# A change to a kernel

A Trainium2 kernel in raw Bass. Each change is traced through the code before it is run; then its result is given, and at the end why.

## The inputs

From the reference program:

~~~python
D_MODEL = 1024
BATCH = 1
SEQ = 512
DEPTH = 2
CHUNK = 64
N_EVEN = (DEPTH + 1) // 2
N_ODD = DEPTH // 2
LRU_WIDTH = 512
LRU_BLOCKS = 8
LRU_BLOCK = LRU_WIDTH // LRU_BLOCKS
LRU_CONV = 4
LRU_C = 8.0
SB_HEADS = 8
SB_HEAD_DIM = 64
SB_WIDTH = SB_HEADS * SB_HEAD_DIM
SB_QBLOCK = 128
EVEN_IN = 2 * LRU_WIDTH + 3 * SB_WIDTH
EVEN_MIX = LRU_WIDTH + SB_WIDTH
SW_HEADS = 16
SW_KV_HEADS = 4
SW_GROUPS = SW_HEADS // SW_KV_HEADS
SW_HEAD_DIM = 64
SW_WINDOW = 128
SW_WINDOW_CHUNKS = SW_WINDOW // CHUNK
ODD_IN = (SW_HEADS + 2 * SW_KV_HEADS) * SW_HEAD_DIM
ROPE_THETA = 10000.0
D_FF = 2816
FFN_CONV = 3
RMS_EPS = 1e-6
kernel_name = "hybrid_rglru_stickbreak_swa_convffn"
~~~

The reference program's inputs, by name, type and shape:

~~~text
x: float32 [1, 512, 1024]
positions: int32 [1, 512]
even_w_in: float32 [1, 1024, 2560]
even_conv_w: float32 [1, 4, 512]
even_conv_b: float32 [1, 512]
lru_w_a: float32 [1, 8, 64, 64]
lru_b_a: float32 [1, 8, 64]
lru_w_x: float32 [1, 8, 64, 64]
lru_b_x: float32 [1, 8, 64]
lru_lambda: float32 [1, 512]
even_w_out: float32 [1, 1024, 1024]
odd_w_qkv: float32 [1, 1024, 1536]
odd_sinks: float32 [1, 16]
odd_w_o: float32 [1, 1024, 1024]
ffn_w_up: float32 [2, 1024, 5632]
ffn_conv_w: float32 [2, 3, 5632]
ffn_conv_b: float32 [2, 5632]
ffn_w_down: float32 [2, 2816, 1024]
norm_mix_pre: float32 [2, 1024]
norm_mix_post: float32 [2, 1024]
norm_ffn_pre: float32 [2, 1024]
norm_ffn_post: float32 [2, 1024]
~~~

## The kernel

This version passes the check below. Parts that the changes do not touch are left out, as marked.

~~~python
from contextlib import ExitStack
import numpy as np
import concourse.bass as bass
from concourse import mybir
F32 = mybir.dt.float32
F32R = mybir.dt.float32r
BF16 = mybir.dt.bfloat16
I32 = mybir.dt.int32
ALU = mybir.AluOpType
ACT = mybir.ActivationFunctionType
AX = mybir.AxisListType
P = 128
T = 512
D = 1024
DT = D // P
TT = T // P
LRU = 512
LT = LRU // P
HD = 64
SB_HEADS = 8
PAIRS = SB_HEADS // 2
# ... lines 22 to 27 left out
SCALE = HD ** -0.5
# ... lines 29 to 61 left out
U_V = U_QKV + 2
# ... lines 63 to 94 left out
def build(nc, io, out):
    es = ExitStack()
    def sem(name):
        return es.enter_context(nc.semaphore(name))
    base = (nc.sbuf_base + 31) // 32 * 32
    where = [base]
    def at(name, shape, dt, offset):
        return nc.alloc_sbuf_tensor_at(name, shape, dt, offset=offset)
# ... lines 103 to 109 left out
    def place(name, shape, dt):
        t = at(name, shape, dt, where[0])
# ... lines 112 to 114 left out
    for s in range(RING):
        w_lo.append(at(f"w_lo{s}", [P, UK, 2, P], F32R, where[0]))
        w_raw.append(place(f"w_raw{s}", [P, UK, 2, P], F32))
        w_hi.append(place(f"w_hi{s}", [P, UK, 2, P], F32R))
    x = place("x", [P, DT, T], F32)
    m_at = where[0]
    m = at("m", [P, DT, T], F32, m_at)
    hx_hi = place("hx_hi", [P, DT, T], F32R)
    hx_lo_f32 = at("hx_lo_f32", [P, DT, T], F32, where[0])
# ... lines 124 to 128 left out
    tri_r, ones_r, ident_r, mask_r = (const_r[:, P * i:P * i + P] for i in range(4))
    vec = place("vec", [P, V_ROWS0 + 2 * V_ROWSF], F32)
    nlam = place("nlam", [P, LT], F32)
    plam = place("plam", [P, LT], F32)
    narrow = place("narrow", [P, 10, 8], F32)
    std = place("std", [P, TT], F32)
    rcol = place("rcol", [P, TT], F32)
    sink = place("sink", [P, 8], F32)
    nsink = place("nsink", [P, 8], F32)
    sink_row = place("sink_row", [P, 16], F32)
    rbc = place("rbc", [P, T], F32)
    tables_at = where[0]
    cos_t = place("cos_t", [P, T], F32)
    sin_t = place("sin_t", [P, T], F32)
    sumsq_at = where[0]
    sumsq = place("sumsq", [P, T], F32)
    tmp0 = where[0]
    ug = place("ug", [P, T], F32)
    uv = place("uv", [P, T], F32)
    cg = place("cg", [P, T], F32)
    cv = place("cv", [P, T], F32)
    begin_at(128)
    g0 = where[0]
    big0 = g0 + 320
    g_hi = place("g_hi", [P, FT, T], F32R)
    g_lo = place("g_lo", [P, FT, T], F32R)
    where[0] += big0 - g0
    assert where[0] <= nc.sbuf_usable_end, (where[0], nc.sbuf_usable_end)
    sq = [at(f"sq{b}", [P, T], F32, tmp0 + (0, 2, 3)[b] * T * 4) for b in range(3)]
    diag = at("diag", [P, TT, P], F32, tmp0 + T * 4)
    class big:
        at_ = big0
    def inbig(name, shape, dt):
        t = at(name, shape, dt, big.at_)
        big.at_ += size(shape, dt)
# ... lines 164 to 181 stand in the diff
    ya_hi = at("ya_hi", [P, LT, T], F32R, big.at_)
    lru_a = at("lru_a", [P, LT, T], F32, big.at_)
    lru_r = inbig("lru_r", [P, LT, T], F32)
    ya_lo = at("ya_lo", [P, LT, T], F32R, big.at_)
    lru_i = inbig("lru_i", [P, LT, T], F32)
    gr = at("gr", [P, LT, T], F32, big.at_)
    lru_th = inbig("lru_th", [P, LT, T], F32)
    x_in = at("x_in", [P, TT, D], F32, lru0)
    vrow = at("vrow", [P, 5, P], F32, lru0 + TT * D * 4)
    pos_i = at("pos_i", [P, T], I32, big.at_)
    assert big.at_ + T * 4 <= nc.sbuf_usable_end
    gate_w = at("gate_w", [P, 2, LT, P], F32, tables_at)
    ang, turns, angc = (at(n, [P, T], F32, big0 + (24 + i) * T * 4) for i, n in enumerate(("ang", "turns", "angc")))
    for layer in range(2):
        x_at = big0 + (1 + layer) * DT * T * 4
        w_lo.append(at(f"w_lo_x{layer}", [P, UK, 2, P], F32R, x_at))
        w_raw.append(at(f"w_raw_x{layer}", [P, UK, 2, P], F32, x_at))
        w_hi.append(at(f"w_hi_x{layer}", [P, UK, 2, P], F32R, x_at + DT * T * 4))
    for slots, t in ((w_lo, hx_lo), (w_raw, hx_lo_f32)):
        slots.append(t[:, :, HALF:T].rearrange("p k (b n) -> p k b n", b=2))
    big.at_ = big0
    y_hi = inbig("y_hi", [P, DT, T], F32R)
    y_lo = inbig("y_lo", [P, DT, T], F32R)
    mix0 = big.at_
    big.at_ = mix0
    qr = inbig("qr", [P, KV, NCH, 2, CHUNK], F32)
    kk = at("kk", [P, KV, T], F32, tmp0)
    assert tmp0 + KV * T * 4 <= big0
    v1 = inbig("v1", [P, TT, KV * HD], F32)
    v1s = inbig("v1s", [P, TT, KV * HD], F32)
    rp, rsw = [], []
    for i in range(2):
        if i:
            w_hi.append(at("w_hi_o", [P, UK, 2, P], F32R, big.at_))
        rp.append([inbig(f"rp{i}{b}", [P, T], F32) for b in range(2)])
        rsw.append([inbig(f"rsw{i}{b}", [P, T], F32) for b in range(2)])
    prob = [inbig(f"prob{b}", [P, 8, P], F32) for b in range(2)]
    probT = [inbig(f"probT{b}", [P, 8, P], F32) for b in range(2)]
    m_tok = at("m_tok", [P, TT, D], F32, m_at)
    x_tok = at("x_tok", [P, TT, D], F32, m_at + TT * D * 4)
    last_gain = at("last_gain", [P, D], F32, tables_at)
    ps = es.enter_context(nc.psum_tensor("ps", [P, 8 * T], F32))
    def bank(b, n=1):
        return ps[:, T * b:T * (b + n)]
# ... lines 226 to 255 left out
        return n if n < 4 else 6 + n % 2
    def gate_bank(g):
        return bank(g % 3)
    SB_OUT = 3
    def sb_set(h):
        return 3 * (h % 2)
    ident_in, warm_ready = sem("ident_in"), sem("warm_ready")
    const_in, vec_in, pos_in, gates_in, sink_in = (sem(n) for n in (
        "const_in", "vec_in", "pos_in", "gates_in", "sink_in"))
    x_loaded = [sem(f"x_loaded{q}") for q in range(4)]
    first_in = [sem(f"first_in{n}") for n in range(8)]
    first_hi, first_lo, pregain_in = sem("first_hi"), sem("first_lo"), sem("pregain_in")
    w_loaded = [sem(f"w_loaded{s}") for s in range(RING + 3)]
    w_hi_done, w_lo_done, unit_done, group_evac = (sem(n) for n in (
        "w_hi_done", "w_lo_done", "unit_done", "group_evac"))
    half_mm, half_evac = sem("half_mm"), sem("half_evac")
    zeroed, consts_cast, vec_mm, vec_done, xt_mm, xt_copied = (sem(n) for n in (
        "zeroed", "consts_cast", "vec_mm", "vec_done", "xt_mm", "xt_copied"))
    hx_hi_done, hx_ready, post_t, x_new, m_first = (sem(n) for n in (
        "hx_hi_done", "hx_ready", "post_t", "x_new", "m_first"))
    sq_done, sum_done, ms_mm, std_done, rcol_done, diag_done, bc_mm, rbc_done = (sem(n) for n in (
        "sq_done", "sum_done", "ms_mm", "std_done", "rcol_done", "diag_done", "bc_mm", "rbc_done"))
    psq_done, psum_done, pms_mm, pstd_done, prcol_done, pdiag_done, pbc_mm = (sem(n) for n in (
        "psq_done", "psum_done", "pms_mm", "pstd_done", "prcol_done", "pdiag_done", "pbc_mm"))
    ahalf_mm, ahalf_evac = sem("ahalf_mm"), sem("ahalf_evac")
    psq_last = sem("psq_last")
    setup_v, setup_a = sem("setup_v"), sem("setup_a")
    xc_center, xc_tap, gate_mm, gate_act, lru_act, lru_dve = (sem(n) for n in (
        "xc_center", "xc_tap", "gate_mm", "gate_act", "lru_act", "lru_dve"))
    y_hi_done, y_ready = sem("y_hi_done"), sem("y_ready")
    ya_hi_done, ya_ready, yb_hi_done, yb_ready = (sem(n) for n in ("ya_hi_done", "ya_ready", "yb_hi_done", "yb_ready"))
# ... lines 287 to 292 stand in the diff
    rope_raw, rope_tables, rope_cos, rope_mul, rope_done, v_shift, v_raw = (sem(n) for n in (
        "rope_raw", "rope_tables", "rope_cos", "rope_mul", "rope_done", "v_shift", "v_raw"))
    k_copied, sinkm_done = sem("k_copied"), sem("sinkm_done")
    s_mm, smax_done, negm_done, p_done, ex_done, sw_step, pn_done, pt_mm, pt_copied, o_mm = (sem(n) for n in (
        "s_mm", "smax_done", "negm_done", "p_done", "ex_done", "sw_step", "pn_done", "pt_mm", "pt_copied", "o_mm"))
    last_gain_in, xtok_mm, xtok_copied, mtok_mm, mtok_sq, mtok_done = (sem(n) for n in (
        "last_gain_in", "xtok_mm", "xtok_copied", "mtok_mm", "mtok_sq", "mtok_done"))
    tok_sum, tok_std, tok_rms, out_done, stored = (sem(n) for n in ("tok_sum", "tok_std", "tok_rms", "out_done", "stored"))
    PHASES = [U_IN, U_OUT[0], U_UP[0], U_DOWN[0], U_QKV, U_OUT[1], U_UP[1], U_DOWN[1]]
    FFN_TAPS = V_ROWS0
    def ffn_vec(layer, what, j):
        return FFN_TAPS + V_ROWSF * layer + 2 * FT * what + j
    def gain(which, layer, i):
        c = 16 * which + 8 * layer + i
        return vec[:, c:c + 1]
    def col(c):
        return vec[:, bass.ds(c, 1)] if not isinstance(c, int) else vec[:, c:c + 1]
    def tile_(t, i):
        return t[:, bass.ds(i, 1), :].rearrange("p a t -> p (a t)") if not isinstance(i, int) else t[:, i, :]
    def sw_kw(s, c):
        return HD if s % 2 == 0 and c == 0 else P
    def by_head(t):
        return t.rearrange("p (h c) -> p h c", h=2)
    def y_tokens(t, s):
        kv, hf = s // 2, s % 2
        return t[:, 2 * kv:2 * kv + 2, HALF * hf:HALF * hf + HALF].rearrange("p g (c t) -> p g c t", t=CHUNK)
    def values_out():
        return bank(O_BANK).rearrange("p (c g t) -> p g c t", c=4, g=2)
    def split_at(layer, u):
        return {0: u + 4, 1: None, 2: None}.get(u - U_UP[layer], u + 2)
    block = es.enter_context(nc.Block())
# ... lines 324 to 333 left out
    def _(sp_):
        def slot_free(u, i=None, per=0):
            if i is not None:
# ... lines 337 to 339 left out
        def load(u, src, dst=None):
            s = slot(u)
            sp_.dma_start(w_raw[s][:] if dst is None else dst, src).then_inc(w_loaded[s], 16)
        def cols(w, c0, n=2 * P):
            c = slice(c0, c0 + n) if isinstance(c0, int) else bass.ds(c0, n)
# ... lines 345 to 347 left out
        def load_cols(u, w, c0):
            slot_free(u)
            load(u, cols(w, c0), whole(slot(u)))
# ... lines 351 to 363 left out
        rows = [(io[n].rearrange("l (i c) -> (l i) c", c=P), 16) for n in ("norm_mix_post", "norm_ffn_pre", "norm_ffn_post")]
        rows.append((io["even_conv_w"][0].rearrange("k (i c) -> (k i) c", c=P), 16))
        rows.append((io["even_conv_b"][0].rearrange("(i c) -> i c", c=P), 4))
        rows.append((io["lru_b_a"][0].rearrange("(i a) c -> i (a c)", a=2), 4))
        rows.append((io["lru_b_x"][0].rearrange("(i a) c -> i (a c)", a=2), 4))
        rows.append((io["lru_lambda"][0].rearrange("(i c) -> i c", c=P), 4))
        for src, n in rows:
# ... lines 371 to 380 left out
        sp_.dma_start(pos_i[:], io["positions"][0:1, :].broadcast_to([P, T])).then_inc(pos_in, 16)
        sp_.dma_start(sink_row[:], io["odd_sinks"][0:1, :].broadcast_to([P, 16])).then_inc(sink_in, 16)
# ... lines 383 to 389 left out
        for layer in range(2):
            if layer == 1:
# ... lines 392 to 397 left out
                for j, c0 in enumerate((D, 0, D + KV * HD, 256)):
                    load_cols(U_QKV + j, w_qkv, c0)
# ... lines 400 to 404 left out
                for kv in range(KV):
                    a, b = kv % 2, 1 - kv % 2
                    sp_.dma_start(kk[HD * b:HD * b + HD, kv, :], kk[HD * a:HD * a + HD, kv, :]).then_inc(k_copied, 16)
# ... lines 408 to 416 left out
                sp_.dma_start(last_gain[:], io["norm_ffn_post"][1:2, :].broadcast_to([P, D])).then_inc(last_gain_in, 16)
# ... lines 418 to 456 left out
    def _(pool):
        pool.memset(gate_w[:], 0.0).then_inc(zeroed, 1)
        def pre_norm(p):
            for i in range(1, DT):
                pool.wait_ge(sq_done, DT * p + i + 1)
                if i == 1:
                    if p:
                        pool.wait_ge(pms_mm, 2 * p)
                    ins = pool.tensor_tensor(sumsq[:], sq[0][:], sq[1][:], ALU.add)
                else:
                    pool.wait_ge(sum_done, pre_sums(p) + i - 1)
                    ins = pool.tensor_tensor(sumsq[:], sumsq[:], sq[i % 2][:], ALU.add)
                ins.then_inc(sum_done, 1)
        def whole_sums(bi, n):
            for i in range(1, n):
                pool.wait_ge(psq_done, post_squares(bi) + i + 1)
                if i == 1:
                    pool.wait_ge(ms_mm, bi + 1)
                    ins = pool.tensor_tensor(sumsq[:], sq[0][:], sq[1][:], ALU.add)
                else:
                    pool.wait_ge(psum_done, post_sums(bi) + i - 1)
                    ins = pool.tensor_tensor(sumsq[:], sumsq[:], sq[i % 3][:], ALU.add)
                ins.then_inc(psum_done, 1)
        def half_sums(bi, h):
            for j in range(2):
                q = 2 + 3 * h + j
                pool.wait_ge(psq_done, post_squares(bi) + q + 1)
                for b in range(2):
                    pool.wait_ge(psum_done, post_sums(bi) + 1 + 5 * h + 2 * j + b)
                    pool.tensor_tensor(sumsq[:, tokens_of(h)], sumsq[:, tokens_of(h)], sq[q % 3][:, tokens_of(b)], ALU.add).then_inc(psum_done, 1)
        def last_sum(bi, h):
# ... lines 488 to 490 left out
            pool.tensor_tensor(sumsq[:, tokens_of(h)], sumsq[:, tokens_of(h)], sq[q % 3][:, 0:HALF], ALU.add).then_inc(psum_done, 1)
# ... lines 492 to 509 left out
    def _(act):
        def split_hi(u, k=UK, i=None, per=RING, cnt=0):
            s = slot(u)
            at_ = loaded_at(u)
            act.wait_ge(w_loaded[s], at_ if i is None else i * cnt + at_)
            act.activation(w_hi[s][:, 0:k], w_raw[s][:, 0:k], ACT.Copy).then_inc(w_hi_done, 1)
# ... lines 516 to 542 left out
        def first_split_hi(n):
            u, ks = first_piece(n)
            act.wait_ge(first_in[n], 16)
            act.activation(w_hi[u][:, ks], w_raw[u][:, ks], ACT.Copy).then_inc(piece_signal(n, first_hi, w_hi_done), 1)
# ... lines 547 to 556 left out
                first_split_hi(i)
            act.wait_ge(xt_copied, i - 1)
            square(0, i - 2, x[:, i - 2, :])
            act.wait_ge(xt_copied, i + 1)
            act.activation(hx_hi[:, i, :], x[:, i, :], ACT.Identity, scale=gain(0, 0, i)).then_inc(hx_hi_done, 1)
            if i % 2 == 0:
                first_split_hi(i + 1)
        for i in (DT - 2, DT - 1):
            square(0, i, x[:, i, :])
        split_hi(2)
        root(0)
        act.wait_ge(setup_v, 1)
        act.activation(narrow[:, 1, 0:LT], narrow[:, 0, 0:LT], ACT.Exp, scale=-1.0).then_inc(setup_a, 1)
        def sines():
            act.wait_ge(setup_v, 3)
            act.activation(sin_t[:], ang[:], ACT.Sin).then_inc(setup_a, 1)
            act.activation(cos_t[:], angc[:], ACT.Sin).then_inc(setup_a, 1)
        def z_of(h):
            return bank(sb_set(h), 3)[:, 0:SPAN]
        def sb_softplus(h):
            act.wait_ge(z_mm, h // 2 + 1)
            if h >= 2:
                act.wait_ge(cum_mm, h - 1)
            t = sp[h % 2]
            act.activation(t[:], z_of(h), ACT.Abs).then_inc(abs_done, 1)
            act.wait_ge(abs_done, h + 1)
            act.activation(t[:], t[:], ACT.Exp, scale=-1.0).then_inc(exp_done, 1)
            act.wait_ge(exp_done, h + 1)
            act.activation(t[:], t[:], ACT.Ln, bias=1.0).then_inc(ln_done, 1)
        def sb_hi(h):
            act.wait_ge(sp_done, h + 1)
# ... lines 588 to 593 stand in the diff
        def sb_out(p):
            act.wait_ge(av_mm, p + 1)
            act.activation(yb_hi[:, p, :], bank(SB_OUT), ACT.Copy).then_inc(yb_hi_done, 1)
        def center_tap(t):
            act.wait_ge(half_evac, 6 + t + 1)
            act.activation(xc[:, t, :], (ug, uv)[t % 2][:], ACT.Identity, scale=col(V_CONV + 12 + t),
                           bias=col(V_CONVB + t)).then_inc(xc_center, 1)
        def lru_gates():
            for t in range(LT):
                for b, (dst, bias) in enumerate(((lru_r, V_BA), (lru_i, V_BX))):
                    act.wait_ge(gate_mm, 2 * t + b + 1)
                    act.activation(dst[:, t, :], gate_bank(2 * t + b), ACT.Sigmoid, bias=col(bias + t)).then_inc(gate_act, 1)
            act.wait_ge(setup_v, 2)
            act.wait_ge(gate_act, 2 * LT)
            for t in range(LT):
                act.activation(lru_th[:, t, :], lru_r[:, t, :], ACT.Tanh, scale=plam[:, t:t + 1]).then_inc(lru_act, 1)
            act.preload_act_table_set("natural_log_exp_and_others")
        def lru_decays():
            act.wait_ge(lru_act, LT)
            for t in range(LT):
                act.activation(lru_a[:, t, :], lru_r[:, t, :], ACT.Exp, scale=nlam[:, t:t + 1]).then_inc(lru_act, 1)
        act.preload_act_table_set("natural_log_exp_and_others")
        act.wait_ge(vec_done, 2)
        split_hi(3)
        split_hi(4)
        for p in range(PAIRS):
            for e in range(2):
# ... lines 621 to 626 stand in the diff
            if p == 2:
                lru_decays()
            else:
                split_hi(5 + 2 * p)
            if p == 3:
                act.wait_ge(half_evac, 2 * N_IN)
                act.activation(gr[:], gr[:], ACT.Gelu_apprx_tanh).then_inc(lru_act, 1)
                act.preload_act_table_set("natural_log_exp_and_others")
            for e in range(2):
                sb_weights(2 * p + e)
            if p == 0:
                split_hi(6)
                center_tap(2)
                sb_out(0)
                center_tap(3)
            if p == 1:
                split_hi(8)
                sb_out(1)
                lru_gates()
            if p == 2:
                split_hi(9)
                act.wait_ge(lru_dve, 3)
                act.activation(lru_th[:], lru_th[:], ACT.Sqrt).then_inc(lru_act, 1)
                act.preload_act_table_set("natural_log_exp_and_others")
                sb_out(2)
                split_hi(10)
        act.wait_ge(lru_dve, 4 + LT + 1)
        act.activation(ya_hi[:], xc[:], ACT.Copy).then_inc(ya_hi_done, 1)
        sb_out(3)
        split_hi(12)
# ... lines 657 to 670 left out
        def half_out(bi, h, j, u):
            i = 3 if bi == 1 else 1 + j
            half_square(bi, h, j, u)
            act.activation(m[:, 2 * i:2 * i + 2, tokens_of(h)], halves(out_half_bank(u, h)),
                           ACT.Copy).then_inc(group_evac if h else ahalf_evac, 1)
        def raw(i):
# ... lines 677 to 680 left out
            for b in range(2):
                act.activation(halves(rp[i % 2][b][:]), out_tile(u, group_banks(group_of(u)), b), ACT.Copy,
# ... lines 683 to 717 left out
        def ffn_up(layer, j, u, i=None):
# ... lines 719 to 721 left out
            if i is not None or j or layer:
                act.wait_ge(prod_done, f)
            act.activation(cg[:], ug[:], ACT.Identity, scale=col(ffn_vec(layer, 2, j)), bias=col(ffn_vec(layer, 3, j))).then_inc(center, 1)
            act.wait_ge(group_evac, evacuated(g) if i is None else i * RING + evacuated(g))
            if i is not None or j or layer:
# ... lines 727 to 729 left out
            if v is not None:
# ... lines 731 to 734 left out
            act.activation(tile_(g_hi, j), cv[:], ACT.Copy).then_inc(g_hi_done, 1)
# ... lines 736 to 743 left out
        def last_down():
            n = len(WIDE_K)
            for half in range(2):
                for c in range(n):
# ... lines 748 to 753 left out
                    if half == 0 and c < 4:
                        for i in (2 * c, 2 * c + 1):
                            act.wait_ge(xtok_mm, i + 1)
                            act.activation(x_tok[:, :, P * i:P * i + P], bank(turn_bank(i)).rearrange("p (t c) -> p t c", c=P),
                                           ACT.Copy).then_inc(xtok_copied, 1)
# ... lines 759 to 791 left out
        for t in range(TT):
            c0 = T * group_banks(group_of(U_V)) + 256 * t
            act.activation(v1[:, t, :], ps[:, c0:c0 + 256], ACT.Identity, scale=rcol[:, t:t + 1]).then_inc(v_raw, 1)
# ... lines 795 to 809 left out
        def sw_copy(s, q):
# ... lines 811 to 813 left out
            act.activation(probT[s % 2][:, 4 * q:4 * q + 4, :], bank(T_BANK).rearrange("p (e k) -> p e k", k=P),
                           ACT.Copy).then_inc(pt_copied, 1)
        def sw_out(s):
            act.wait_ge(o_mm, s + 1)
            act.activation(y_tokens(y_hi, s), values_out(), ACT.Copy).then_inc(y_hi_done, 1)
# ... lines 819 to 836 left out
    def _(dve):
        def split_lo(u, k=UK, i=None):
            s = slot(u)
            dve.wait_ge(w_hi_done, u + 1 if i is None else i * RING + (u + 1))
            dve.tensor_tensor(w_lo[s][:, 0:k], w_raw[s][:, 0:k], w_hi[s][:, 0:k], ALU.subtract).then_inc(w_lo_done, 1)
# ... lines 842 to 862 left out
        def first_split_lo(n):
            u, ks = first_piece(n)
            piece_wait(dve, n, first_hi, w_hi_done)
            dve.tensor_tensor(w_lo[u][:, ks], w_raw[u][:, ks], w_hi[u][:, ks], ALU.subtract).then_inc(piece_signal(n, first_lo, w_lo_done), 1)
# ... lines 867 to 869 left out
        for i in range(2):
            first_split_lo(i)
            dve.wait_ge(hx_hi_done, i + 1)
            dve.scalar_tensor_tensor(out=hx_lo[:, i, :], in0=bank(6 + i), scalar=gain(0, 0, i), in1=hx_hi[:, i, :],
                                     op0=ALU.mult, op1=ALU.subtract).then_inc(hx_ready, 1)
        for i in range(2):
            dve.tensor_copy(x[:, i, :], bank(6 + i)).then_inc(xt_copied, 1)
        for i in range(2, DT):
# ... lines 878 to 882 left out
            dve.scalar_tensor_tensor(out=hx_lo[:, i, :], in0=x[:, i, :], scalar=gain(0, 0, i), in1=hx_hi[:, i, :],
                                     op0=ALU.mult, op1=ALU.subtract).then_inc(hx_ready, 1)
            if i % 2 == 0:
                first_split_lo(i + 1)
            if i == 5:
                dve.wait_ge(const_in, 16)
                dve.tensor_scalar(tri_r[:], tri, -1.0, None, ALU.mult)
                dve.tensor_scalar(ones_r[:], ones, -1.0, None, ALU.mult)
                dve.tensor_copy(ident_r[:], ident)
                dve.tensor_copy(mask_r[:], mask).then_inc(consts_cast, 1)
# ... lines 893 to 895 left out
        lam = vec[:, V_LAM:V_LAM + LT]
        dve.scalar_tensor_tensor(out=narrow[:, 0, 0:LT], in0=lam, scalar=-1.0, in1=lam, op0=ALU.mult, op1=ALU.max).then_inc(setup_v, 1)
# ... lines 898 to 900 left out
        chain = sem("setup_chain")
# ... lines 902 to 906 left out
        def rotary_angles():
# ... lines 908 to 915 left out
            step(dve.tensor_scalar(turns[:], ang[:], float(1 / (2 * np.pi)), magic, ALU.mult, ALU.add))
            step(dve.tensor_scalar(turns[:], turns[:], -magic, None, ALU.add))
            for c in (c1, c2, c3):
                step(dve.scalar_tensor_tensor(out=ang[:], in0=turns[:], scalar=-c, in1=ang[:], op0=ALU.mult, op1=ALU.add))
            step(dve.tensor_scalar(turns[:], ang[:], float(np.pi / 2), -2 * float(np.pi), ALU.is_gt, ALU.mult))
            step(dve.scalar_tensor_tensor(out=angc[:], in0=ang[:], scalar=float(np.pi / 2), in1=turns[:], op0=ALU.add, op1=ALU.add))
            step(dve.tensor_scalar(ang[:], ang[:], pi, -pi, ALU.min, ALU.max))
            dve.tensor_scalar(angc[:], angc[:], pi, -pi, ALU.min, ALU.max).then_inc(setup_v, 1)
        def softplus_lambda():
            e, s, s2, q = (narrow[:, r, 0:LT] for r in (1, 2, 3, 4))
            dve.wait_ge(setup_a, 1)
            step(dve.tensor_scalar(s, e, 2.0, None, ALU.add))
            step(dve.reciprocal(s, s))
            step(dve.tensor_tensor(s, s, e, ALU.mult))
            step(dve.tensor_tensor(s2, s, s, ALU.mult))
            step(dve.tensor_scalar(q, s2, 1.0 / 17, None, ALU.mult))
            for k in (15, 13, 11, 9, 7, 5, 3):
                step(dve.scalar_tensor_tensor(out=q, in0=q, scalar=1.0 / k, in1=s2, op0=ALU.add, op1=ALU.mult))
            step(dve.scalar_tensor_tensor(out=q, in0=q, scalar=1.0, in1=s, op0=ALU.add, op1=ALU.mult))
            step(dve.tensor_scalar(s, vec[:, V_LAM:V_LAM + LT], -1.0, 0.0, ALU.mult, ALU.max))
            step(dve.scalar_tensor_tensor(out=q, in0=q, scalar=2.0, in1=s, op0=ALU.mult, op1=ALU.add))
            step(dve.tensor_scalar(plam[:], q, 8.0, None, ALU.mult))
            dve.tensor_scalar(nlam[:], q, -8.0, None, ALU.mult).then_inc(setup_v, 1)
        def rotary_signs():
            dve.wait_ge(setup_a, 3)
            step(dve.tensor_scalar(sin_t[:], sin_t[:], rope_sign, None, ALU.mult))
            dve.wait_ge(sink_in, 16)
            v = sink_row[:].rearrange("p (k g h) -> p g k h", g=2, h=2)
            for g in range(2):
                step(dve.tensor_copy(sink[64 * g:64 * g + 64, :].rearrange("p (h k) -> p k h", h=2), v[64 * g:64 * g + 64, g]))
            step(dve.tensor_scalar(nsink[:], sink[:], -1.0, None, ALU.mult))
        def z_of(h):
            return bank(sb_set(h), 3)[:, 0:SPAN]
        def sb_softplus(h):
            dve.wait_ge(ln_done, h + 1)
            t = sp[h % 2]
# ... lines 952 to 958 stand in the diff
        def half_done(n):
            if n % 2:
                dve.wait_ge(unit_done, n // 2 + 1)
            else:
                dve.wait_ge(half_mm, n // 2 + 1)
        def evac_q(n, t):
            half_done(n)
            dve.tensor_tensor(qT[:, t, :], bank(half_bank(n)), rbc[:], ALU.mult).then_inc(half_evac, 1)
        def evac_k(n, t):
            half_done(n)
            dve.scalar_tensor_tensor(out=kT[t][:], in0=bank(half_bank(n)), scalar=SCALE, in1=rbc[:],
                                     op0=ALU.mult, op1=ALU.mult).then_inc(half_evac, 1)
        def evac_v(n, c0):
            half_done(n)
            for t in (2 * (n % 2), 2 * (n % 2) + 1):
                ins = dve.tensor_scalar(v0[:, t, c0:c0 + 256], bank(half_bank(n))[:, 256 * (t % 2):256 * (t % 2) + 256], rcol[:, t:t + 1], None, ALU.mult)
            ins.then_inc(half_evac, 1)
        def evac_xr(n, t):
            half_done(n)
            if t >= 2:
                dve.wait_ge(xc_tap, 3 * (t - 1))
            dve.tensor_tensor((ug, uv)[t % 2][:], bank(half_bank(n)), rbc[:], ALU.mult).then_inc(half_evac, 1)
        def taps(t):
            dve.wait_ge(xc_center, t + 1)
            for s in range(1, 4):
                if s > 1:
                    dve.wait_ge(xc_tap, 3 * t + s - 1)
                dve.scalar_tensor_tensor(out=xc[:, t, s:], in0=(ug, uv)[t % 2][:, 0:T - s], scalar=col(V_CONV + 4 * (3 - s) + t),
                                         in1=xc[:, t, s:], op0=ALU.mult, op1=ALU.add).then_inc(xc_tap, 1)
        def evac_gr(n, t):
            half_done(n)
            dve.tensor_tensor(gr[:, t, :], bank(half_bank(n)), rbc[:], ALU.mult).then_inc(half_evac, 1)
        def evac(n):
            u, b = n // 2, n % 2
            if u in (0, 5):
                evac_q(n, 2 * (u == 5) + b)
            elif u in (1, 6):
                evac_k(n, 2 * (u == 6) + b)
            elif u in (2, 7):
                evac_v(n, 256 * (u == 7))
            elif u in (3, 4):
                evac_xr(n, 2 * (u - 3) + b)
            else:
                evac_gr(n, 2 * (u - 8) + b)
        dve.wait_ge(rbc_done, 1)
        for n in range(4):
            evac(n)
        softplus_lambda()
        split_lo(3)
        evac(4)
        split_lo(4)
# ... lines 1010 to 1019 stand in the diff
                taps(1)
                split_lo(5)
                split_lo(6)
                evac(8)
                sb_out(0)
                taps(2)
                evac(9)
                taps(3)
            if p == 1:
                split_lo(7)
                split_lo(8)
                evac(12)
                sb_out(1)
                evac(13)
                dve.wait_ge(gate_act, 2 * LT)
                dve.tensor_tensor(lru_i[:], lru_i[:], xc[:], ALU.mult).then_inc(lru_dve, 1)
            if p == 2:
                dve.wait_ge(lru_act, 2 * LT)
                dve.wait_ge(lru_dve, 1)
                dve.tensor_tensor(xc[:], lru_a[:], lru_a[:], ALU.mult).then_inc(lru_dve, 1)
                dve.wait_ge(lru_dve, 2)
                dve.scalar_tensor_tensor(out=lru_th[:], in0=xc[:], scalar=1.0, in1=lru_th[:], op0=ALU.add, op1=ALU.mult).then_inc(lru_dve, 1)
                split_lo(9)
                dve.wait_ge(lru_act, 2 * LT + 1)
                dve.tensor_tensor(lru_i[:], lru_i[:], lru_th[:], ALU.mult).then_inc(lru_dve, 1)
                dve.wait_ge(lru_dve, 4)
                evac(16)
                sb_out(2)
                split_lo(10)
                evac(17)
                for t in range(LT):
                    dve.tensor_tensor_scan(out=xc[:, t, :], data0=lru_a[:, t, :], data1=lru_i[:, t, :], initial=0.0,
                                           op0=ALU.mult, op1=ALU.add).then_inc(lru_dve, 1)
        split_lo(11)
        dve.wait_ge(lru_act, 2 * LT + 2)
        dve.wait_ge(lru_dve, 4 + LT)
        dve.tensor_tensor(xc[:], xc[:], gr[:], ALU.mult).then_inc(lru_dve, 1)
        dve.wait_ge(ya_hi_done, 1)
        dve.tensor_tensor(ya_lo[:], xc[:], ya_hi[:], ALU.subtract).then_inc(ya_ready, 1)
# ... lines 1059 to 1061 left out
        dve.wait_ge(cum_mm, SB_HEADS)
# ... lines 1063 to 1075 left out
        def boundary(bi, post, pre, last, splits):
# ... lines 1077 to 1087 left out
            def add(h, i):
                dve.wait_ge(post_t, 2 * DT * bi + DT * h + i + 1)
                dve.tensor_tensor(x[:, i, tokens_of(h)], x[:, i, tokens_of(h)], bank(6 + h)[:, HALF:T], ALU.add).then_inc(x_new, 1)
            def lo(h, i):
                dve.wait_ge(hx_hi_done, DT + 2 * DT * bi + DT * h + i + 1)
                dve.scalar_tensor_tensor(out=hx_lo[:, i, tokens_of(h)], in0=x[:, i, tokens_of(h)], scalar=gain(*pre, i),
                                         in1=hx_hi[:, i, tokens_of(h)], op0=ALU.mult, op1=ALU.subtract).then_inc(hx_ready, 1)
            post_inverse(bi, 0)
            for h in range(2):
                dve.wait_ge(pbc_mm, 2 * bi + h + 1)
                for i in range(2):
                    normed(h, i)
                    add(h, i)
                for i in range(DT):
# ... lines 1102 to 1104 left out
                    if i + 2 < DT:
                        normed(h, i + 2)
                        add(h, i + 2)
# ... lines 1108 to 1119 left out
        def ffn_up(layer, j, u, i=None):
# ... lines 1121 to 1123 left out
            dve.wait_ge(unit_done, u + 1 if i is None else i * RING + (u + 1))
            if i is not None or j or layer:
# ... lines 1126 to 1128 left out
            for s in (1, 2):
                for b, (src, dst) in enumerate(((ug, cg), (uv, cv))):
# ... lines 1131 to 1134 left out
                    dve.scalar_tensor_tensor(out=dst[:, s:], in0=src[:, 0:T - s], scalar=col(ffn_vec(layer, 2 - s, j + FT * b)),
                                             in1=dst[:, s:], op0=ALU.mult, op1=ALU.add).then_inc(tapped, 1)
            v = split_at(layer, u)
            if v is not None:
# ... lines 1139 to 1143 left out
            dve.tensor_tensor(tile_(g_lo, j), cv[:], tile_(g_hi, j), ALU.subtract).then_inc(g_ready, 1)
        def token_gains(half, t):
# ... lines 1146 to 1148 left out
            if half == 1:
                dve.tensor_tensor(narrow[:, t, 4:5], narrow[:, t, 0:1], narrow[:, t, 1:2], ALU.add).then_inc(tok_sum, 1)
# ... lines 1151 to 1159 left out
            for h in range(2):
                part = slice(h * D // 2, (h + 1) * D // 2)
                dve.scalar_tensor_tensor(out=m_tok[:, t, part], in0=m_tok[:, t, part], scalar=rcol[:, t:t + 1],
                                         in1=x_tok[:, t, part], op0=ALU.mult, op1=ALU.add).then_inc(out_done, 1)
# ... lines 1164 to 1197 left out
        def rope_finish(i):
# ... lines 1199 to 1210 left out
            for b in range(2):
                dve.wait_ge(rope_cos, 2 * i + b + 1)
                dve.wait_ge(rope_mul, 2 * i + b + 1)
                if i == 0:
                    for h in range(2):
                        hh = slice(HD * h, HD * h + HD)
                        dve.tensor_tensor(kk[hh, 2 * b + h, :], r[b][hh, :], sw[b][hh, :], ALU.add).then_inc(rope_done, 1)
                else:
                    chunks = [t[b][:].rearrange("p (c t) -> p c t", t=CHUNK) for t in (r, sw)]
                    dve.tensor_tensor(qr[:, i - 1, :, b, :], chunks[0], chunks[1], ALU.add).then_inc(rope_done, 1)
        def sink_of(t, s):
            return by_head(t[:])[:, :, s // 2:s // 2 + 1].broadcast_to([P, 2, 4])
        def sw_max(s):
# ... lines 1224 to 1229 left out
            if s % 2 == 0:
                dve.tensor_reduce(top[:, :, 0], bk[:, :, 0, 0:HD], AX.X, ALU.max)
# ... lines 1232 to 1237 left out
            dve.tensor_tensor(by_head(narrow[:, o + 3, 0:8]), sink_of(sink, s), top, ALU.add).then_inc(sinkm_done, 1)
        def sw_norm(s):
            o = 4 * (s % 2)
            dve.wait_ge(ex_done, s + 1)
            dve.tensor_tensor(narrow[:, o + 1, 0:8], narrow[:, o + 1, 0:8], narrow[:, o + 2, 0:8], ALU.add).then_inc(sw_step, 1)
# ... lines 1243 to 1246 left out
            if s % 2 == 0:
                pr = prob[s % 2][:, 0:8:4, 0:HD]
                dve.tensor_tensor(pr, pr, by_head(r)[:, :, 0:1].broadcast_to([P, 2, HD]), ALU.mult)
            for h in range(2):
# ... lines 1251 to 1253 left out
                dve.tensor_tensor(pr, pr, r[:, e0:e1].unsqueeze(2).broadcast_to([P, e1 - e0, P]), ALU.mult).then_inc(pn_done, 1)
        def sw_lo(s):
            dve.wait_ge(y_hi_done, s + 1)
            dve.tensor_tensor(y_tokens(y_lo, s), values_out(), y_tokens(y_hi, s), ALU.subtract).then_inc(y_ready, 1)
# ... lines 1258 to 1283 left out
    def _(pe):
# ... lines 1285 to 1288 left out
        def unit_ready(u, i=None):
            pe.wait_ge(w_lo_done, u + 1 if i is None else i * RING + (u + 1))
        def banks_free(g, i=None):
            if i is not None:
# ... lines 1293 to 1314 left out
        def tokens(u, b0, hooks):
            s = slot(u)
            for t in range(TT):
                dst = ps[:, T * b0 + 256 * t:T * b0 + 256 * t + 256]
# ... lines 1319 to 1394 left out
        def unit(u, src, i=None, hooks=None):
# ... lines 1396 to 1398 left out
            columns(u, range(UK), src, group_banks(g), signal_first=src is y, hooks=hooks).then_inc(unit_done, 1)
# ... lines 1400 to 1434 left out
                piece_wait(pe, k + 1, first_lo, w_lo_done)
        first_two(start_ready, fill_start)
        def half(n, between=None):
            u, b = n // 2, n % 2
            dst = bank(half_bank(n))
            if n == 5:
                pe.wait_ge(std_done, 1)
            if n >= 6:
                pe.wait_ge(half_evac, n - 1)
            unit_ready(u)
            if u in (2, 7):
                for t in (2 * b, 2 * b + 1):
                    tt = slice(P * t, P * t + P)
                    for k in range(UK):
                        if between:
                            between(UK * (t % 2) + k)
                        r = [w[slot(u)][:, k].rearrange("p b n -> p (b n)") for w in (w_hi, w_lo)]
                        last = three(dst[:, 256 * (t % 2):256 * (t % 2) + 256], hx_hi[:, k, tt], hx_lo[:, k, tt], r[0], r[1], k == 0, k == UK - 1)
            else:
                for k in range(UK):
                    last = three(dst, *weights(u, k, b), hx_hi[:, k, :], hx_lo[:, k, :], k == 0, k == UK - 1)
                    if k == UK - 1:
                        last.then_inc(unit_done if b else half_mm, 1)
                    if between:
                        between(k)
                return
            last.then_inc(unit_done if b else half_mm, 1)
        def sb_z(p):
            pe.wait_ge(half_evac, (4, 4, 13, 14)[p])
            if p:
# ... lines 1465 to 1501 stand in the diff
            if g == 0:
                pe.wait_ge(gates_in, 64)
            if g >= 3:
                pe.wait_ge(gate_act, g - 2)
            pe.wait_ge(xc_tap, 3 * (t + 1))
            pe.matmul(gate_bank(g), gate_w[:, b, t, :], xc[:, t, :], start=True, stop=True).then_inc(gate_mm, 1)
        def lru_gates(k):
            for g in {2: (0, 1), 3: (2,), 4: (3,), 5: (4,), 6: (5,), 7: (6, 7)}.get(k, ()):
                lru_gate(g)
        def mixer_out(layer, k):
            if layer == 1:
                return y_hi[:, k, :], y_lo[:, k, :]
            return (ya_hi[:, k, :], ya_lo[:, k, :]) if k < LT else (yb_hi[:, k - LT, :], yb_lo[:, k - LT, :])
        def out_whole(layer, ks, first=False, end=False):
            u = U_OUT[layer]
            for k in ks:
                for b in range(2):
                    last = three(bank(group_banks(group_of(u)) + b), *weights(u, k, b), *mixer_out(layer, k),
                                 first and k == ks[0], end and k == ks[-1])
                    if end and k == ks[-1] and b == 0:
                        last.then_inc(m_first, 1)
            if end:
                last.then_inc(unit_done, 1)
        def out_half(layer, j, h, k, first, last):
            u = U_OUT[layer] + j
            hi, lo = mixer_out(layer, k)
            for b in range(2):
                dst = out_half_bank(u, h)[:, tokens_of(b)]
                ins = three(dst, *weights(u, k, b), hi[:, tokens_of(h)], lo[:, tokens_of(h)], first and b == 0, last and b == 1)
            return ins
# ... lines 1532 to 1708 left out
        def sw_scores(s):
# ... lines 1710 to 1716 left out
            for c in range(4):
                kw = sw_kw(s, c)
                k0 = max(CHUNK * (4 * hf + c - 1), 0)
                for h in range(2):
                    rows = slice(HD * h, HD * h + HD)
                    dst = bank(S_BANKS + h)[:, P * c:P * c + kw]
                    last = pe.matmul(dst, qr[rows, kv, 4 * hf + c].rearrange("p g t -> p (g t)"), kk[rows, kv, k0:k0 + kw],
# ... lines 1724 to 1733 left out
        def sw_values(s):
# ... lines 1735 to 1740 left out
            for cc in range(4):
                c = 4 * hf + cc
                kw = sw_kw(s, cc)
                v = v1[0:HD, 0] if c == 0 else (v1[:, (c - 1) // 2] if c % 2 else v1s[:, c // 2])
                for h in range(2):
                    last = pe.matmul(bank(O_BANK)[HD * h:HD * h + HD, P * cc:P * cc + P], v[:, HD * kv:HD * kv + HD],
# ... lines 1747 to 1829 left out
def _consts():
# ... lines 1831 to 1836 left out
    half = HD // 2
    c[:, 4 * P] = (10000.0 ** (-np.arange(half) / half)).astype(np.float32)[np.arange(P) % half]
    c[:, 4 * P + 1] = np.where(np.arange(P) % HD < half, -1.0, 1.0)
    return c
def kernel(**inputs):
# ... lines 1842 to 1845 left out
    for name in _INS + ["consts"]:
        a = _consts() if name == "consts" else np.ascontiguousarray(inputs[name])
        arrays[f"in_{name}"] = a
        io[name] = nc.dram_tensor(f"in_{name}", a.shape, mybir.dt.from_np(a.dtype), kind="ExternalInput").ap()
# ... lines 1850 to 1853 left out
~~~

## The check

Each version is built for the chip and then run in the instruction-level simulator with its race detector on. The run must end, and the outputs must be finite and agree with the reference within bounds. A version can fail by a data race, a semaphore race, a deadlock, NaN or inf, wrong values, a read of memory that it has not written, or a refusal by the build. The simulator fills memory that was never written with NaN and refuses most reads of bytes that still belong to an earlier tile.

## Change 1, to the kernel above

~~~diff
--- before.py
+++ after.py
@@ -164,18 +164,31 @@
         assert big.at_ <= where[0], name
         return t
     SPAN = sum(T - P * j for j in range(TT))
-    OFF = [0, T, 2 * T, T + (T - P)]
+    TAIL = 3 * P
+    def block_at(j, q):
+        return {0: 0, 1: T, 2: 2 * T}[q - j] + P * j if q - j < 3 else T + TAIL
     yb_hi = inbig("yb_hi", [P, LT, T], F32R)
     yb_lo = inbig("yb_lo", [P, LT, T], F32R)
     v0 = inbig("v0", [P, TT, LRU], F32)
+    q_at = big.at_
     qT = inbig("qT", [P, LT, T], F32)
+    K_AT = [big.at_, sumsq_at, tmp0 + 2 * T * 4, tmp0 + 3 * T * 4]
     kT = [inbig("kT0", [P, T], F32), sumsq] + [at(f"kT{2 + i}", [P, T], F32, tmp0 + (2 + i) * T * 4) for i in range(2)]
-    sp, sp_lo, sp_hi, z_s = [], [], [], []
+    sp, sp_lo, sp_hi, z_s, z_at = [], [], [], [], []
     for e in range(2):
         sp_lo.append(at(f"sp_lo{e}", [P, SPAN], F32R, big.at_))
         sp.append(inbig(f"sp{e}", [P, SPAN], F32))
+        z_at.append(big.at_)
         z_s.append(at(f"z_s{e}", [P, SPAN], F32, big.at_))
         sp_hi.append(inbig(f"sp_hi{e}", [P, SPAN], F32R))
+    z_wide = [at(f"z_wide{e}", [P, 3, T], F32, z_at[e]) for e in range(2)]
+    tail, tail_lo, tail_hi = [], [], []
+    for h in range(SB_HEADS):
+        p = h // 2
+        here = q_at + p * T * 4 if h % 2 == 0 else K_AT[p]
+        tail.append(at(f"tail{h}", [P, TAIL], F32, here))
+        tail_lo.append(at(f"tail_lo{h}", [P, TAIL], F32R, here))
+        tail_hi.append(at(f"tail_hi{h}", [P, TAIL], F32R, big0 + (h % 2) * LT * T * 4 + p * T * 4))
     warm = at("warm", [P, HALF], F32, big0)
     lru0 = big.at_
     xc = inbig("xc", [P, LT, T], F32)
@@ -287,6 +300,7 @@
     z_mm, abs_done, exp_done, ln_done, sp_done, sp_hi_done, sp_lo_done = (sem(n) for n in (
         "z_mm", "abs_done", "exp_done", "ln_done", "sp_done", "sp_hi_done", "sp_lo_done"))
     cum_mm, w_done, av_mm = (sem(n) for n in ("cum_mm", "w_done", "av_mm"))
+    tail_sum, tail_done, tail_hi_done, tail_lo_done = (sem(n) for n in ("tail_sum", "tail_done", "tail_hi_done", "tail_lo_done"))
     scaled, center, tapped, gelu_done, prod_done, g_hi_done, g_ready = (sem(n) for n in (
         "scaled", "center", "tapped", "gelu_done", "prod_done", "g_hi_done", "g_ready"))
     rope_sw = [[sem(f"rope_swapped{i}{b}") for b in range(2)] for i in range(2)]
@@ -588,6 +602,9 @@
             if h >= 2:
                 act.wait_ge(av_mm, h // 2)
             act.activation(sp_hi[h % 2][:], sp[h % 2][:], ACT.Copy).then_inc(sp_hi_done, 1)
+        def sb_tail_hi(h):
+            act.wait_ge(tail_done, h + 1)
+            act.activation(tail_hi[h][:], tail[h][:], ACT.Copy).then_inc(tail_hi_done, 1)
         def sb_weights(h):
             act.wait_ge(cum_mm, h + 1)
             act.activation(z_s[h % 2][:], z_of(h), ACT.Exp).then_inc(w_done, 1)
@@ -621,6 +638,7 @@
                 sb_softplus(2 * p + e)
             for e in range(2):
                 sb_hi(2 * p + e)
+                sb_tail_hi(2 * p + e)
             if p == 0:
                 center_tap(0)
                 center_tap(1)
@@ -952,7 +970,17 @@
             dve.scalar_tensor_tensor(out=t[:], in0=z_of(h), scalar=0.0, in1=t[:], op0=ALU.max, op1=ALU.add).then_inc(sp_done, 1)
         def sb_lo(h):
             dve.wait_ge(sp_hi_done, h + 1)
+            dve.wait_ge(tail_done, h + 1)
             dve.tensor_tensor(sp_lo[h % 2][:], sp[h % 2][:], sp_hi[h % 2][:], ALU.subtract).then_inc(sp_lo_done, 1)
+        def sb_tail(h):
+            t = sp[h % 2]
+            dve.wait_ge(sp_done, h + 1)
+            dve.tensor_tensor(tail[h][:, 0:2 * P], t[:, T + P:T + TAIL], t[:, 2 * P:T], ALU.add).then_inc(tail_sum, 1)
+            dve.wait_ge(tail_sum, h + 1)
+            dve.tensor_tensor(tail[h][:, 2 * P:TAIL], t[:, 2 * T + P:SPAN], tail[h][:, P:2 * P], ALU.add).then_inc(tail_done, 1)
+        def sb_tail_lo(h):
+            dve.wait_ge(tail_hi_done, h + 1)
+            dve.tensor_tensor(tail_lo[h][:], tail[h][:], tail_hi[h][:], ALU.subtract).then_inc(tail_lo_done, 1)
         def sb_out(p):
             dve.wait_ge(yb_hi_done, p + 1)
             dve.tensor_tensor(yb_lo[:, p, :], bank(SB_OUT), yb_hi[:, p, :], ALU.subtract).then_inc(yb_ready, 1)
@@ -1010,10 +1038,14 @@
         evac(5)
         for p in range(PAIRS):
             sb_softplus(2 * p)
+            sb_tail(2 * p)
             evac(6 + 4 * p)
             sb_softplus(2 * p + 1)
             sb_lo(2 * p)
+            sb_tail(2 * p + 1)
             sb_lo(2 * p + 1)
+            sb_tail_lo(2 * p)
+            sb_tail_lo(2 * p + 1)
             evac(7 + 4 * p)
             if p == 0:
                 taps(0)
@@ -1465,37 +1497,42 @@
                 pe.wait_ge(yb_ready, p)
             if p == 2:
                 pe.wait_ge(gate_act, 2 * LT)
-            for j in (0, 1, 3, 2):
+            for j, q in [(j, j + n) for n in range(TT) for j in range(TT - n)]:
                 for e in range(2):
                     rows = slice(HD * e, HD * e + HD)
-                    c0 = T * sb_set(e) + OFF[j]
-                    pe.matmul(ps[:, c0:c0 + T - P * j], kT[p][rows, P * j:P * j + P], qT[rows, p, P * j:T], start=j != 3, stop=False,
-                              skip_group_check=True)
-            for j in range(TT):
-                for e in range(2):
-                    c0 = T * sb_set(e) + OFF[j]
-                    last = pe.matmul(ps[:, c0:c0 + P], ident_r[:], mask_r[:], start=False, stop=False, skip_group_check=True)
+                    c0 = T * sb_set(e) + block_at(j, q)
+                    pe.matmul(ps[:, c0:c0 + P], kT[p][rows, P * j:P * j + P], qT[rows, p, P * q:P * q + P],
+                              start=j == 0 and q < 3, stop=False, skip_group_check=True)
+            for e in range(2):
+                last = pe.matmul(bank(sb_set(e)).rearrange("p (j c) -> p j c", c=P), ident_r[:],
+                                 mask_r[:].unsqueeze(1).broadcast_to([P, TT, P]), start=False, stop=False, skip_group_check=True)
             last.then_inc(z_mm, 1)
         def sb_cum(h):
             pe.wait_ge(sp_lo_done, h + 1)
-            for j in range(TT):
-                for jj in range(j, TT):
-                    n = T - P * jj
-                    c0 = T * sb_set(h) + OFF[j] + P * (jj - j)
-                    for part in (sp_hi[h % 2], sp_lo[h % 2]):
-                        last = pe.matmul(ps[:, c0:c0 + n], (tri_r if jj == j else ones_r)[:], part[:, OFF[jj]:OFF[jj] + n],
-                                         start=False, stop=(jj == TT - 1 and part is sp_lo[h % 2]), skip_group_check=True)
+            z = ps[:, T * sb_set(h):T * sb_set(h) + SPAN]
+            for part in (sp_hi[h % 2], sp_lo[h % 2]):
+                for c, n in ((0, T), (T, T), (2 * T, 2 * P)):
+                    pe.matmul(z[:, c:c + n], tri_r[:], part[:, c:c + n], start=False, stop=c == 0 and part is sp_lo[h % 2],
+                              skip_group_check=True)
+                pe.matmul(z[:, T:T + TAIL], ones_r[:], part[:, P:T], start=False, stop=False, skip_group_check=True)
+            pe.wait_ge(tail_lo_done, h + 1)
+            for part in (tail_hi[h], tail_lo[h]):
+                pe.matmul(z[:, 2 * T:SPAN], ones_r[:], part[:, 0:2 * P], start=False, stop=part is tail_lo[h], skip_group_check=True)
+                last = pe.matmul(z[:, T + TAIL:2 * T], ones_r[:], part[:, 2 * P:TAIL], start=False, stop=part is tail_lo[h], skip_group_check=True)
             last.then_inc(cum_mm, 1)
+        def weights_of(e, j, q0, q1):
+            if q1 - q0 == 1:
+                return z_s[e][:, block_at(j, q0):block_at(j, q0) + P]
+            return z_wide[e][:, 0:q1 - q0, P * j:P * j + P]
         def sb_av(p):
             pe.wait_ge(w_done, 2 * p + 2)
             if p in (0, 2):
                 pe.wait_ge(half_evac, 6 if p == 0 else 16)
-            for j in range(TT):
-                n = T - P * j
+            for j, q0, q1 in ((0, 0, 3), (0, 3, 4), (1, 1, 4), (2, 2, 4), (3, 3, 4)):
                 for e in range(2):
                     c = HD * (2 * p + e)
-                    last = pe.matmul(bank(SB_OUT)[HD * e:HD * e + HD, P * j:T], v0[:, j, c:c + HD], z_s[e][:, OFF[j]:OFF[j] + n],
-                                     start=j == 0, stop=j == TT - 1, skip_group_check=True)
+                    last = pe.matmul(bank(SB_OUT)[HD * e:HD * e + HD, P * q0:P * q1], v0[:, j, c:c + HD], weights_of(e, j, q0, q1),
+                                     start=j == q0 == 0, stop=j == TT - 1, skip_group_check=True)
             last.then_inc(av_mm, 1)
         def lru_gate(g):
             t, b = g // 2, g % 2
~~~

### Trace

**Step 1. The hunks in order.**
- Layout: `OFF` goes and `block_at(j, q)` comes; `z_wide`, `tail`, `tail_lo`, `tail_hi` are views over qT, kT, sp_hi/z_s and yb bytes.
- Semaphores: `tail_sum`, `tail_done`, `tail_hi_done`, `tail_lo_done`.
- Scalar engine: `sb_tail_hi(h)` after each `sb_hi`.
- Vector engine: `sb_tail`, `sb_tail_lo`, and a `tail_done` wait in `sb_lo`.
- Vector loop: `sb_tail` and `sb_tail_lo` are inserted before `evac(7 + 4 * p)`.
- Tensor engine: `sb_z` by 128-column blocks, one wide mask matmul per head, `sb_cum` using tails, `sb_av` using strided weights.

**Step 2. The block map.** SPAN = 512+384+256+128 = 1280. By q−j: diagonal 0 is at 0, 128, 256, 384; diagonal 1 at 512, 640, 768; diagonal 2 at 1024, 1152; diagonal 3 at T+TAIL = 896. These ten blocks tile 0..1280 without overlap, and none crosses a 512-column bank.

**Step 3. `sb_z` flags.** The order is (0,0),(1,1),(2,2),(3,3),(0,1),(1,2),(2,3),(0,2),(1,3),(0,3). `start=j == 0 and q < 3` fires at columns 0, 512 and 1024, the first write in each of the three banks. Could (0,3) at 896 meet old bits? The Trainium skill's PSUM page says a first_mm matmul clears the bits of the whole bank over the written quadrants; (0,1) did that to bank 1, so 896 is overwritten. All outputs span 128 partitions. The row tiles at partitions 0 and 64 write different bank sets, 0–2 and 3–5. That closes the flags.

**Step 4. The mask.** All four diagonal blocks are in the set's first bank, and the output is `[P, 4, 128]` against mask_r broadcast to `[P, 4, 128]`, 512 columns. The stride 0 is on a moving read, not a write. Bits are set, so the mask is added once to each diagonal block. `z_mm` rides on the e=1 matmul; matmuls complete in program order, so it covers e=0 too.

**Step 5. Cumulative algebra.** The required value for (j,q) is tri·sp(j,q) + ones·Σ sp(jj,q), jj=j+1..q. The tri matmuls cover 0:512, 512:1024, 1024:1280, hence all ten blocks.
- Diagonal 1: `z[:, T:T+TAIL]` takes `part[:, P:T]`, so (0,1) takes sp(1,1), and (2,3) takes sp(3,3). Correct.
- Diagonal 2: tail[0:256] = t[640:896] + t[256:512], giving sp(1,2)+sp(2,2) for (0,2) and sp(2,3)+sp(3,3) for (1,3). Correct.
- Diagonal 3: tail[256:384] = t[1152:1280] + tail[128:256] = sp(1,3)+sp(2,3)+sp(3,3). Correct, and added at 896:1024.

Both hi and lo parts are applied. Each output stays in one bank. No `start` appears, so nothing clears partial sums. `stop` on only part of a bank matters little: the same page says last_mm has no effect on hardware, and every call carries `skip_group_check=True`.

**Step 6. `sb_av`.** z_wide plane stride is 512. (0,0,3) reads 0, 512, 1024; (1,1,4) reads 128, 640, 1152; (2,2,4) reads 256, 768; (0,3,4) reads 896 and (3,3,4) reads 384. All match `block_at`; the largest end is 1280. z_wide declares 1536 columns, but the last 256 are never named. All bytes were written by `sb_weights` over 0:1280, covered by `w_done` ≥ 2p+2. Output 0:384 has start; 384:512 has `j == q0 == 0` false, finds clear bits and overwrites; the later ones accumulate. The two e values use separate quadrants.
Is `[64, 384]` out against `[128, 3, 128]` moving accepted? Element counts agree and the operand's partition step is one row. The Trainium skill describes operands by independent step/count patterns. Whether the builder compares ranks is not printed, so this stays a small build risk.

**Step 7. Tail bytes.** From big0: yb_hi 0, yb_lo 8192, v0 16384, qT 24576, kT0 32768, sp0 34816. tail[2p] is 1536 bytes inside qT[:, p] (2048), tail[2p+1] inside kT[p]; `K_AT[0]` is taken after qT, so it equals kT0, and the others equal sumsq, cg, cv.
Could tail overwrite a q or k still to be read? `sb_tail(h)` waits `sp_done` h+1, behind ln_done and `z_mm` p+1, so all pair-p score matmuls are finished. Could an evacuation write over a live tail? evac 2 and 3 fill kT0/kT1 before pair 0; evac 10–13 fill qT[2], qT[3], kT2, kT3 in p==1 or earlier, before tail[4..7]. No overlap in time.

**Step 8. tail_hi over yb.** tail_hi[2p] lies in yb_hi[:, p], tail_hi[2p+1] in yb_lo[:, p]. The scalar `sb_out(p)` waits `av_mm` p+1; av follows both cums of that pair, and each cum waited `tail_lo_done`. So the tensor and vector reads of tail_hi are finished. yb_lo is written after yb_hi_done. Output projection reads yb only after it has been written. `warm` shares the first 1024 bytes; its fill is announced by a hidden `warm_ready` user, and the warm-up reads precede sb_z on the tensor queue, which precedes `tail_done`.

**Step 9. sp reuse.** `sp_lo` aliases sp, so `sb_lo` would destroy sb_tail's source; `dve.wait_ge(tail_done, h + 1)` closes it, and tail_done's op itself waited tail_sum. The next Abs into sp[h%2] waits `cum_mm` h−1. Does that cover the vector tail reads? cum(h−2) waited tail_lo_done, after them. The in-tail read-after-write has `tail_sum`. The page warns that adjacent vector ops need a semaphore for this; they have one. z_s over sp_hi waits cum_mm h+1, after hi's last read.

**Step 10. Deadlock.** For p=0 the vector engine runs softplus(0), tail(0), evac(6), softplus(1), lo(0), tail(1), lo(1), tail_lo(0), tail_lo(1), evac(7). The scalar engine runs softplus(0), softplus(1), hi(0), tail_hi(0), hi(1), tail_hi(1).
- lo(0) needs sp_hi_done 1, from hi(0), which needs only sp_done 1.
- tail_hi(0) needs tail_done 1, already issued before evac(6).
- lo(1) needs sp_hi_done 2, from hi(1), which needs sp_done 2.
- tail_lo(1) needs tail_hi_done 2, which needs tail_done 2.

All are issued earlier. For p=2 and p=3 the same order holds with counts 5,6 and 7,8; hi also needs av_mm p, from the previous pair. The added waits before evac(7+4p) depend on no tensor instruction beyond those needed already. Each of the new semaphores has one incrementing engine and monotone thresholds.

**Step 11. Later users.** w_raw_x0 (16384) and w_hi_x0 (32768) cover v0 and kT0; a load over v0 must already follow av(3), hence cum(1). sumsq, cg and cv are next used by squares of the output projection, which need its first unit completed and thus cum(7). The deciding load waits are left out, but nothing printed moves them earlier.

**Step 12. Operands.** tail_hi and tail_lo are F32R outputs written by ACT.Copy and subtract, as fp32r moving inputs. Vector adds are SBUF fp32, partition start 0, 256 and 128 columns. No SBUF growth.

**Step 13. Weighing.** No fault was found. The riskiest access is sb_lo overwriting sp beneath sb_tail, closed by the `tail_done` wait; next is tail_hi over yb, closed by `av_mm`. What remains is possible builder objection to the mixed-rank matmul. The forecast is a pass.

Verdict before the run: it passes the check (chance of passing: 84 in 100).

### Result

The version read memory that it had not written, or went out of bounds.

~~~text
RuntimeError: Attempt to read data for sbuf tensor z_wide0_103 (id: 60) accessed memory that's potentially conflicting with
  - z_s0_97 (line 102, 
~~~

## Trying a fix

The message refuses a read of `z_wide0_103` because its bytes conflict with `z_s0_97`; it is cut after "(line 102,". `sb_weights(0)` writes the exponentials through `z_s[0]`, 1280 columns. `z_wide[0]` is a separate allocation at the same address, and nothing writes it. `sb_av(0)` waits for `w_done` 2, and its first matmul, `(0, 0, 3)`, then reads `z_wide[0]` at columns 0, 512 and 1024. The order and the columns are right, but the bytes belong to `z_s[0]`. The `return z_wide[e]` line sets this off, for both values of `e`. A repair has to reach the same columns through the tensor that was written. In 128-column blocks of `z_s`, block `j + 4 * d` holds column `P * j + T * d`, so a step of 4 over ten blocks supplies the strided operand. Writing through `z_wide` instead would move the refusal to the single-block reads. The tails and their splits are each read under the name that wrote them.

~~~diff
--- before.py
+++ after.py
@@ -175,12 +175,10 @@
     K_AT = [big.at_, sumsq_at, tmp0 + 2 * T * 4, tmp0 + 3 * T * 4]
     kT = [inbig("kT0", [P, T], F32), sumsq] + [at(f"kT{2 + i}", [P, T], F32, tmp0 + (2 + i) * T * 4) for i in range(2)]
-    sp, sp_lo, sp_hi, z_s, z_at = [], [], [], [], []
+    sp, sp_lo, sp_hi, z_s = [], [], [], []
     for e in range(2):
         sp_lo.append(at(f"sp_lo{e}", [P, SPAN], F32R, big.at_))
         sp.append(inbig(f"sp{e}", [P, SPAN], F32))
-        z_at.append(big.at_)
         z_s.append(at(f"z_s{e}", [P, SPAN], F32, big.at_))
         sp_hi.append(inbig(f"sp_hi{e}", [P, SPAN], F32R))
-    z_wide = [at(f"z_wide{e}", [P, 3, T], F32, z_at[e]) for e in range(2)]
     tail, tail_lo, tail_hi = [], [], []
     for h in range(SB_HEADS):
@@ -1524,5 +1522,5 @@
             if q1 - q0 == 1:
                 return z_s[e][:, block_at(j, q0):block_at(j, q0) + P]
-            return z_wide[e][:, 0:q1 - q0, P * j:P * j + P]
+            return z_s[e][:].rearrange("p (b c) -> p b c", c=P)[:, j:j + 4 * (q1 - q0) - 3:4, :]
         def sb_av(p):
             pe.wait_ge(w_done, 2 * p + 2)
~~~

Every weight read now names `z_s`, which `sb_weights` wrote over all 1280 columns. The slices pick blocks 0, 4, 8, then 1, 5, 9, then 2, 6, the same columns as before, and the last ends at 1280. The new risks are the stepped slice on a rearranged view and the three-dimensional moving operand beside a two-dimensional output, which the build already accepted. A later fault hidden by this early stop is possible, but the traced order gives none, so a pass is likely. Chance of passing: 85 in 100.

The patched version passed the check.

The pass confirms that the wide reads under the name `z_s` are accepted, with a three-dimensional moving operand beside a two-dimensional output. The patch, not run on a chip, only quiets the check: the same bytes are read in the same order, no wait is added, and only the alias is given up. No run tested the tail hunks alone. In the forecast, "the last ends at 1280" fits block 9; block 6 ends at 896.

## Why change 1 failed

The check's text gives the rule: most reads of bytes that still belong to an earlier tile are refused, so address and order do not suffice. Before the change `sb_av` read `z_s[e][:, OFF[j]:OFF[j] + n]`, the written name itself. A chip should not be harmed (not run): the SBUF page describes an operand by start address and step/count pairs, and the `w_done` wait orders the reads.

On a chip. Only the checker objects to this; by the code and the pages no harm to the result on a chip follows (not run).

The trace in hindsight. Step 6 went wrong. It says "All bytes were written by `sb_weights` over 0:1280", which settles addresses and order but not the name. Its doubt went to operand rank, which step 13 repeated as the remaining risk; the patched version passed with those ranks unchanged.

Step 11 is also inexact. `w_hi_x0` starts at 32768 and is likely 8192 bytes long (the value of `UK` is left out). It then covers kT0, all of sp0 and the first 1024 bytes of sp_hi0, not kT0 alone. No fault is shown there.

To carry over. When a change adds a second tensor over existing bytes to get another shape, find a write through that exact name before its first read. Under this checker, a finished and correctly ordered write through the other name does not count.
